# Odd-layer two-by-two block products: moving part of the weight hi/lo split from the vector engine to an accumulating DMA, with the on-chip space rebalanced

A Trainium2 kernel in Tile, reviewed for correctness before it was run.

## The reference

~~~python
import jax, jax.numpy as jnp
from jax import lax
import numpy as np
D_MODEL = 1024
BATCH = 1
SEQ = 512
DEPTH = 2
CHUNK = 64
EPS = 1e-6
A_HEADS = 4
A_WIDTH = D_MODEL
A_HEAD_DIM = A_WIDTH // A_HEADS
CONV_WIDTH = 4
B_HEADS = 8
B_WIDTH = D_MODEL
B_HEAD_DIM = B_WIDTH // B_HEADS
SB_BLOCK = 128
POOL_WINDOWS = (2, 4, 8, 16)
C_GROUPS = len(POOL_WINDOWS)
C_WIDTH = 2 * D_MODEL
C_GROUP_DIM = C_WIDTH // C_GROUPS
N_EVEN = (DEPTH + 1) // 2
N_ODD = DEPTH // 2
EVEN_SPLITS = [A_WIDTH] * 5 + [A_HEADS] * 2 + [B_WIDTH] * 4
EVEN_IN = sum(EVEN_SPLITS)
EVEN_OUT = A_WIDTH + B_WIDTH
ODD_IN = 2 * C_WIDTH
kernel_name = "hybrid_mlstm_stickbreak_pool_trunk"
def rmsnorm(x, g):
    xf = x.astype(jnp.float32)
    y = xf * lax.rsqrt(jnp.mean(xf * xf, axis=-1, keepdims=True) + EPS)
    return y * g.astype(jnp.float32)
def causal_dwconv(x, w):
    K = w.shape[0]
    S = x.shape[1]
    xp = jnp.pad(x, ((0, 0), (K - 1, 0), (0, 0)))
    return sum(xp[:, k:k + S] * w[k].astype(jnp.float32) for k in range(K))
def split_cols(u, sizes):
    idx = list(np.cumsum(sizes)[:-1])
    return jnp.split(u, idx, axis=-1)
def mlstm(q, k, v, ig, lf):
    Bn, S, H, dh = q.shape
    nc = S // CHUNK
    k = k * (dh ** -0.5)
    def chunks4(t):
        return t.reshape(Bn, nc, CHUNK, H, dh).transpose(1, 0, 3, 2, 4)
    def chunks3(t):
        return t.reshape(Bn, nc, CHUNK, H).transpose(1, 0, 3, 2)
    xs = (chunks4(q), chunks4(k), chunks4(v), chunks3(ig), chunks3(lf))
    tri = jnp.tril(jnp.ones((CHUNK, CHUNK), dtype=bool))
    def step(carry, inp):
        C, n, m = carry
        qc, kc, vc, ic, fc = inp
        b = jnp.cumsum(fc, axis=-1)
        Dm = jnp.where(tri, b[..., :, None] - b[..., None, :] + ic[..., None, :], -1e30)
        m_inter = b + m[..., None]
        m_t = jnp.maximum(m_inter, jnp.max(Dm, axis=-1))
        W = jnp.exp(Dm - m_t[..., None])
        Sc = jnp.einsum('bhtd,bhsd->bhts', qc, kc) * W
        s_inter = jnp.exp(m_inter - m_t)
        num = (jnp.einsum('bhts,bhsd->bhtd', Sc, vc)
               + s_inter[..., None] * jnp.einsum('bhvk,bhtk->bhtv', C, qc))
        den = jnp.sum(Sc, axis=-1) + s_inter * jnp.einsum('bhk,bhtk->bht', n, qc)
        h = num / jnp.maximum(jnp.abs(den), jnp.exp(-m_t))[..., None]
        g = b[..., -1]
        a = g[..., None] - b + ic
        m_new = jnp.maximum(g + m, jnp.max(a, axis=-1))
        decay = jnp.exp(g + m - m_new)
        wa = jnp.exp(a - m_new[..., None])
        C_new = decay[..., None, None] * C + jnp.einsum('bhs,bhsv,bhsk->bhvk', wa, vc, kc)
        n_new = decay[..., None] * n + jnp.einsum('bhs,bhsk->bhk', wa, kc)
        return (C_new, n_new, m_new), h
    init = (jnp.zeros((Bn, H, dh, dh), jnp.float32),
            jnp.zeros((Bn, H, dh), jnp.float32),
            jnp.zeros((Bn, H), jnp.float32))
    _, hs = lax.scan(step, init, xs)
    return hs.transpose(1, 0, 3, 2, 4).reshape(Bn, S, H * dh)
def stick_breaking(q, k, v):
    S, dh = q.shape[2], q.shape[3]
    scale = dh ** -0.5
    outs = []
    for blk in range(S // SB_BLOCK):
        q0 = blk * SB_BLOCK
        q1 = q0 + SB_BLOCK
        z = jnp.einsum('bhqd,bhkd->bhqk', q[:, :, q0:q1], k[:, :, :q1]) * scale
        mask = jnp.arange(q1)[None, :] < (q0 + jnp.arange(SB_BLOCK))[:, None]
        log_1mb = jnp.where(mask, jax.nn.log_sigmoid(-z), 0.0)
        after = lax.cumsum(log_1mb, axis=3, reverse=True) - log_1mb
        A = jnp.where(mask, jnp.exp(jax.nn.log_sigmoid(z) + after), 0.0)
        outs.append(jnp.einsum('bhqk,bhkd->bhqd', A, v[:, :, :q1]))
    return jnp.concatenate(outs, axis=2)
def multiscale_pool(p):
    S = p.shape[1]
    cs = jnp.cumsum(p, axis=1)
    cs0 = jnp.pad(cs, ((0, 0), (1, 0), (0, 0), (0, 0)))
    t = jnp.arange(S)
    outs = []
    for g, w in enumerate(POOL_WINDOWS):
        upper = cs0[:, 1:, g]
        lower = jnp.pad(cs0[:, :S + 1 - w, g], ((0, 0), (w - 1, 0), (0, 0)))
        cnt = jnp.minimum(t + 1, w).astype(jnp.float32)
        outs.append((upper - lower) / cnt[None, :, None] - p[:, :, g])
    return jnp.stack(outs, axis=2)
def head_norm(h, g, n_heads):
    Bn, S, W = h.shape
    hh = h.reshape(Bn, S, n_heads, W // n_heads)
    hh = hh * lax.rsqrt(jnp.mean(hh * hh, axis=-1, keepdims=True) + EPS)
    return hh.reshape(Bn, S, W) * g.astype(jnp.float32)
def even_layer(x, pre_g, post_g, w_in, conv_w, b_i, b_f, hn_g, w_out):
    Bn, S, _ = x.shape
    h = rmsnorm(x, pre_g)
    u = h @ w_in.astype(jnp.float32)
    qa, ka, va, oa, za, ia, fa, qb, kb, vb, zb = split_cols(u, EVEN_SPLITS)
    qk = jax.nn.silu(causal_dwconv(jnp.concatenate([qa, ka], axis=-1), conv_w))
    qa, ka = qk[..., :A_WIDTH], qk[..., A_WIDTH:]
    ig = ia + b_i.astype(jnp.float32)
    lf = jax.nn.log_sigmoid(fa + b_f.astype(jnp.float32))
    hs = (Bn, S, A_HEADS, A_HEAD_DIM)
    ha = mlstm(qa.reshape(hs), ka.reshape(hs), va.reshape(hs), ig, lf)
    ha = jax.nn.sigmoid(oa) * ha
    ya = head_norm(ha, hn_g, A_HEADS) * jax.nn.silu(za)
    def heads(t):
        return t.reshape(Bn, S, B_HEADS, B_HEAD_DIM).transpose(0, 2, 1, 3)
    hb = stick_breaking(heads(qb), heads(kb), heads(vb))
    hb = hb.transpose(0, 2, 1, 3).reshape(Bn, S, B_WIDTH)
    yb = hb * jax.nn.silu(zb)
    y = jnp.concatenate([ya, yb], axis=-1) @ w_out.astype(jnp.float32)
    return x + rmsnorm(y, post_g).astype(x.dtype)
def odd_layer(x, pre_g, post_g, w_in, pool_w, pool_scale, w_out):
    Bn, S, _ = x.shape
    h = rmsnorm(x, pre_g)
    u = h @ w_in.astype(jnp.float32)
    p, z = u[..., :C_WIDTH], u[..., C_WIDTH:]
    pooled = multiscale_pool(p.reshape(Bn, S, C_GROUPS, C_GROUP_DIM))
    mixed = jnp.einsum('bsgc,gce->bsge', pooled, pool_w.astype(jnp.float32))
    mixed = mixed.reshape(Bn, S, C_WIDTH) * pool_scale.astype(jnp.float32)
    y = (mixed * jax.nn.silu(z)) @ w_out.astype(jnp.float32)
    return x + rmsnorm(y, post_g).astype(x.dtype)
def setup_inputs(seed: int = 0) -> dict:
    key = jax.random.key(seed)
    ks = jax.random.split(key, 14)
    f32 = jnp.float32
    x = jax.random.normal(ks[0], (BATCH, SEQ, D_MODEL), f32)
    pre_norm_g = 1.0 + 0.02 * jax.random.normal(ks[1], (DEPTH, D_MODEL), f32)
    post_norm_g = 1.0 + 0.02 * jax.random.normal(ks[2], (DEPTH, D_MODEL), f32)
    w_in_ab = jax.random.normal(ks[3], (N_EVEN, D_MODEL, EVEN_IN), f32) * D_MODEL ** -0.5
    conv_qk = jax.random.normal(ks[4], (N_EVEN, CONV_WIDTH, 2 * A_WIDTH), f32) * CONV_WIDTH ** -0.5
    bias_i = 0.1 * jax.random.normal(ks[5], (N_EVEN, A_HEADS), f32)
    bias_f = 3.0 + 3.0 * jax.random.uniform(ks[6], (N_EVEN, A_HEADS), f32)
    head_norm_g = 1.0 + 0.02 * jax.random.normal(ks[7], (N_EVEN, A_WIDTH), f32)
    w_out_ab = jax.random.normal(ks[8], (N_EVEN, EVEN_OUT, D_MODEL), f32) * EVEN_OUT ** -0.5
    w_in_c = jax.random.normal(ks[9], (N_ODD, D_MODEL, ODD_IN), f32) * D_MODEL ** -0.5
    pool_w = jax.random.normal(ks[10], (N_ODD, C_GROUPS, C_GROUP_DIM, C_GROUP_DIM), f32) * C_GROUP_DIM ** -0.5
    pool_scale = 1.0 + 0.1 * jax.random.normal(ks[11], (N_ODD, C_WIDTH), f32)
    w_out_c = jax.random.normal(ks[12], (N_ODD, C_WIDTH, D_MODEL), f32) * C_WIDTH ** -0.5
    return {"x": x, "pre_norm_g": pre_norm_g, "post_norm_g": post_norm_g,
            "w_in_ab": w_in_ab, "conv_qk": conv_qk, "bias_i": bias_i, "bias_f": bias_f,
            "head_norm_g": head_norm_g, "w_out_ab": w_out_ab,
            "w_in_c": w_in_c, "pool_w": pool_w, "pool_scale": pool_scale, "w_out_c": w_out_c}
def reference(x, pre_norm_g, post_norm_g, w_in_ab, conv_qk, bias_i, bias_f, head_norm_g,
              w_out_ab, w_in_c, pool_w, pool_scale, w_out_c):
    for layer in range(DEPTH):
        if layer % 2 == 0:
            e = layer // 2
            x = even_layer(x, pre_norm_g[layer], post_norm_g[layer], w_in_ab[e], conv_qk[e],
                           bias_i[e], bias_f[e], head_norm_g[e], w_out_ab[e])
        else:
            o = layer // 2
            x = odd_layer(x, pre_norm_g[layer], post_norm_g[layer], w_in_c[o], pool_w[o],
                          pool_scale[o], w_out_c[o])
    return x
_drawn_inputs = setup_inputs
def setup_inputs(seed=0):
    import zlib
    import numpy as np
    out = dict(_drawn_inputs(seed))
    spreads = {}
    factors = {'post_norm_g': 2.75, 'bias_i': 8.0, 'head_norm_g': 4.288}
    for name, (base, spread) in spreads.items():
        noise = np.random.default_rng([zlib.crc32(name.encode()), seed]).standard_normal(out[name].shape)
        drawn = base * np.exp(spread * noise) if base else spread * noise
        out[name] = __import__('jax').numpy.asarray(drawn.astype(out[name].dtype))
    for name, factor in factors.items():
        out[name] = (out[name] * factor).astype(out[name].dtype)
    return out
~~~

## The kernel before

This version passed the check below.

~~~python
import concourse.bass as bass
import concourse.tile as tile
from concourse import mybir
from concourse.masks import make_identity
F32 = mybir.dt.float32
F32R = mybir.dt.float32r
AF = mybir.ActivationFunctionType
ALU = mybir.AluOpType
PSUM = bass.MemoryType.PSUM
DRAM = bass.MemoryType.DRAM
NOSYNC = mybir.DependencyInfo(mybir.DependencyClass.NoSync, mybir.DependencyReason.DATA)
P = 128
S = 512
D = 1024
NB = S // P
NWARM = 12
WIDE = 4 * 264
EVEN = tuple(range(8, 16)) + tuple(range(8))
EVEN2 = EVEN[12:] + EVEN[:12]
ODD = tuple(range(16))
ODD2 = ODD[12:] + ODD[:12]
EPS = 1e-6
HA, HB = 4, 8
WINDOWS = (2, 4, 8, 16)
QA, KA, VA, OA, ZA, GI = 0, 1024, 2048, 3072, 4096, 5120
QB, KB, VB, ZB = 5128, 6152, 7176, 8200
ROW = (0, 512, 896, 1152)
EN = 1280
TABLE = {AF.Silu: "silu_and_others", AF.Sigmoid: "sigmoid_and_others",
         AF.Exp: "natural_log_exp_and_others", AF.Ln: "natural_log_exp_and_others",
         AF.Sqrt: "sqrt_and_others"}
def body(nc, tc, x, pre_g, post_g, w_in, conv, b_i, b_f, hn_g, w_out, w_in_c, pool_w,
         pool_scale, w_out_c, out):
    V, A, G, T = nc.vector, nc.scalar, nc.gpsimd, nc.tensor
    base = tc.tile_pool(name="base", bufs=1)
    psum = tc.tile_pool(name="psum", bufs=1, space=PSUM)
    dram = tc.tile_pool(name="dram", bufs=1, space=DRAM)
    with base as base, psum as psum, dram as dram:
        def bank(tag, bufs, name):
            return psum.tile([P, 512], F32, tag=tag, bufs=bufs, name=name)
        def pj(name): return bank("pj", 2, name)
        def sc(name): return bank("sc", 2, name)
        def ac(name): return bank("ac", 2, name)
        def xa(name): return bank("xa", 1, name)
        def xb(name): return bank("xb", 1, name)
        table = {"ins": None, "set": None}
        def link(i):
            if table["ins"] is not None:
                tc.add_manual_dep(i.ins, table["ins"].name, NOSYNC, reason="table order")
            table["ins"] = i.ins
        def act(dst, src, func, **kw):
            if table["set"] != TABLE[func]:
                table["set"] = TABLE[func]
                link(A.preload_act_table_set(TABLE[func]))
            link(A.activation(dst, src, func, **kw))
        def split(src, hi, lo):
            A.activation(hi, src, AF.Copy)
            V.tensor_tensor(lo, src, hi.bitcast(F32), op=ALU.subtract)
        def whl(name):
            return (base.tile([P, WIDE], F32R, tag="wh", bufs=4, name=f"wh_{name}"),
                    base.tile([P, WIDE], F32R, tag="wl", bufs=4, name=f"wl_{name}"))
        def load(parts, a, n, name):
            w32 = base.tile([P, 8 * WIDE // 4], F32, tag="w32", bufs=2, name=f"w32_{name}")
            w = w32[:, :a * n].rearrange("p (a n) -> p a n", a=a)
            for eng, dst, src in parts(w):
                eng.dma_start(dst, src.rearrange("(a p) n -> p a n", p=P))
            return w
        def halves(w, name, into=None):
            a, n = w.shape[1], w.shape[2]
            wh, wl = (t[:, :a * n].rearrange("p (a n) -> p a n", a=a) for t in (into or whl(name)))
            split(w, wh, wl)
            return wh, wl
        def mm3(dst, lhs, rhs, first, last, **kw):
            (ah, al), (bh, bl) = lhs, rhs
            T.matmul(dst, lhsT=ah, rhs=bh, start=first, stop=False, **kw)
            T.matmul(dst, lhsT=ah, rhs=bl, start=False, stop=False, **kw)
            T.matmul(dst, lhsT=al, rhs=bh, start=False, stop=last, **kw)
        hTh = base.tile([P, 8, S], F32R, name="hTh")
        hTl = base.tile([P, 8, S], F32R, name="hTl")
        y32 = base.tile([P, 16, S], F32, name="y32")
        yflat = y32.rearrange("p a n -> p (a n)")
        cT = base.tile([P, NB, HA], F32, name="cT")
        xt0 = [yflat[:, i * D:(i + 1) * D] for i in range(4)]
        xs0 = [yflat[:, (4 + i) * D:(5 + i) * D] for i in range(2)]
        gain0 = yflat[:, 6 * D:7 * D]
        xr = x[0].rearrange("(a p) d -> p a d", p=P)
        for n in range(2):
            nc.sync.dma_start(xt0[0][:, n * 512:n * 512 + 512], xr[:, 0, n * 512:n * 512 + 512])
        nc.sync.dma_start(gain0, pre_g[0].partition_broadcast(P))
        ident = base.tile([P, P], F32, name="ident")
        make_identity(nc, ident)
        warm = xa("warm")
        for i in range(NWARM):
            T.matmul(warm[:, :P], lhsT=ident, rhs=ident, start=True, stop=True)
        ones, neg, tri, mean256 = (base.tile([P, P], F32R, name=n)
                                   for n in ("ones", "neg", "tri", "mean256"))
        one = base.tile([P, P], F32, name="one")
        G.memset(one, 1.0)
        G.tensor_copy(ones, one)
        G.tensor_scalar(neg, one, -1.0, None, op0=ALU.mult)
        G.tensor_scalar(mean256, one, 1.0 / 256.0, None, op0=ALU.mult)
        G.affine_select(one, one, pattern=[[-1, P]], base=0, channel_multiplier=1,
                        compare_op=ALU.is_ge, fill=0.0)
        G.tensor_scalar(tri, one, -1.0, None, op0=ALU.mult)
        eps = base.tile([P, 1], F32, name="eps")
        G.memset(eps, EPS)
        invc = base.tile([P, 16], F32, name="invc")
        for t in range(16):
            G.memset(invc[:, t:t + 1], 1.0 / (t + 1))
        vrow = base.tile([88, P], F32, name="vrow")
        gb = base.tile([4, 2], F32, name="gb")
        vecs = base.tile([P, 88], F32, name="vecs")
        def vectors():
            A.dma_start(vrow[0:64], conv[0].rearrange("k (c p) -> (k c) p", p=P))
            A.dma_start(vrow[64:72], hn_g[0].rearrange("(c p) -> c p", p=P))
            A.dma_start(vrow[72:88], pool_scale[0].rearrange("(c p) -> c p", p=P))
            A.dma_start(gb[:, 0:1], b_i.rearrange("a b -> b a"))
            A.dma_start(gb[:, 1:2], b_f.rearrange("a b -> b a"))
            vps = xa("vps")
            T.transpose(vps[:, :88], vrow, ident[:88, :88])
            V.tensor_copy(vecs, vps[:, :88])
        def cw(k, c): return vecs[:, k * 16 + c:k * 16 + c + 1]
        def hg(c): return vecs[:, 64 + c:65 + c]
        def psc(c): return vecs[:, 72 + c:73 + c]
        def rstd(ss, name):
            q, o = (base.tile([P, 1], F32, tag="rs", bufs=6, name=f"{n}_{name}") for n in "qo")
            act(q, ss, AF.Sqrt, scale=1.0 / D, bias=eps)
            V.reciprocal(o, q)
            return o
        def prenorm(xt, xs, tt, gain, name, parts=1, keep=None):
            ss = base.tile([P, 1], F32, tag="ss", bufs=4, name=f"ss_{name}")
            if parts == 1:
                A.activation(xs, xt, AF.Square, accum_out=ss)
            else:
                s2 = base.tile([P, 2], F32, name=f"s2_{name}")
                for n in range(2):
                    cs = slice(n * 512, n * 512 + 512)
                    A.activation(xs[:, cs], xt[:, cs], AF.Square, accum_out=s2[:, n:n + 1])
                V.tensor_tensor(ss, s2[:, 0:1], s2[:, 1:2], op=ALU.add)
            r = rstd(ss, name)
            for half in range(2):
                hs = slice(half * 512, half * 512 + 512)
                V.scalar_tensor_tensor(xs[:, hs], xt[:, hs], r, gain[:, hs], op0=ALU.mult,
                                       op1=ALU.mult)
                tp = sc(f"tp{half}_{name}")
                for j in range(4):
                    k = half * 4 + j
                    T.transpose(tp[:, j * P:(j + 1) * P], xs[:, k * P:(k + 1) * P], ident)
                dst = (slice(None), slice(half * 4, half * 4 + 4), slice(tt * P, tt * P + P))
                tp = tp.rearrange("p (a n) -> p a n", a=4)
                split(tp, hTh[dst], hTl[dst])
                if keep is not None:
                    A.activation(keep[:, half * 4:half * 4 + 4], tp, AF.Copy)
        def col_load(src, name):
            w = load(lambda t: [(nc.sync, t, src)], 8, 256, name)
            return [lambda i=i: halves(w[:, :, i * P:i * P + P], f"{name}_{i}") for i in range(2)]
        def col_proj(w, ps, n0=0, n1=S):
            for k in range(8):
                mm3(ps[:, n0:n1], (w[0][:, k], w[1][:, k]),
                    (hTh[:, k, n0:n1], hTl[:, k, n0:n1]), k == 0, k == 7)
        def project2(src, name):
            for i, w in enumerate(col_load(src, name)):
                ps = pj(f"ps_{name}_{i}")
                col_proj(w(), ps)
                yield ps
        with tc.tile_pool(name="att", bufs=1) as at:
            def qkt(name): return at.tile([P, S], F32R, tag="qk", bufs=11, name=name)
            def tmp(name): return at.tile([P, S], F32, tag="tmp", bufs=7, name=name)
            def phi(name): return at.tile([P, S], F32R, tag="phi", bufs=4, name=name)
            def plo(name): return at.tile([P, S], F32R, tag="plo", bufs=4, name=name)
            def ozt(name): return at.tile([P, S], F32, tag="oz", bufs=7, name=name)
            def vtile(name):
                return (at.tile([P, NB, 256], F32R, tag="vh", bufs=2, name=f"vh_{name}"),
                        at.tile([P, NB, 256], F32R, tag="vl", bufs=2, name=f"vl_{name}"))
            v01 = [vtile(f"vb{h}") for h in range(2)]
            w01 = []
            def values01(tt):
                ps = pj(f"psv01_{tt}")
                ts = slice(tt * P, tt * P + P)
                for k in range(8):
                    wh, wl = w01[k // 2]
                    mm3(ps, (hTh[:, k, ts], hTl[:, k, ts]), (wh[:, k % 2], wl[:, k % 2]),
                        k == 0, k == 7)
                for h in range(2):
                    split(ps[:, 256 * h:256 * h + 256], v01[h][0][:, tt], v01[h][1][:, tt])
            for tt in range(NB):
                prenorm(xt0[tt], xs0[tt % 2], tt, gain0, f"p0{tt}", 1 if tt else 2)
                if tt == 0:
                    for i in range(2):
                        if i:
                            nc.sync.dma_start(xt0[1], xr[:, 1])
                        w = load(lambda t: [(nc.sync, t[:, 2 * j:2 * j + 2],
                                             w_in[0, 512 * i + 256 * j:512 * i + 256 * j + 256,
                                                  VB:VB + 512]) for j in range(2)], 4, 512, f"v01{i}")
                        w01.extend(halves(w[:, 2 * j:2 * j + 2], f"v01{i}{j}") for j in range(2))
                    for t in range(2, NB):
                        nc.sync.dma_start(xt0[t], xr[:, t])
                else:
                    values01(tt - 1)
            vectors()
            values01(NB - 1)
            gates = at.tile([P, NB, 8], F32, name="gates")
            rdr = dram.tile([4, EN + S], F32, name="rdr")
            def gate_rows():
                def row(off, n): return yflat[0:4, off:off + n]
                def blk(t): return t.rearrange("p (a n) -> p a n", a=NB)
                sb = [blk(row(768 * i, 768)) for i in range(2)]
                mb = [blk(row(1536 + 768 * i, 768)) for i in range(2)]
                f0, ig = row(3072, S), row(3584, S)
                d, m, t1 = blk(f0), blk(ig), mb[1][:, :, 64:]
                rows, en = row(1536, EN), row(0, S)
                ips, fps = sc("ips"), sc("fps")
                for tt in range(NB):
                    T.transpose(ips[0:4, tt * P:tt * P + P], gates[:, tt, 0:4], ident)
                    T.transpose(fps[0:4, tt * P:tt * P + P], gates[:, tt, 4:8], ident)
                V.tensor_scalar(ig, ips[0:4], gb[:, 0:1], None, op0=ALU.add)
                V.tensor_scalar(f0, fps[0:4], gb[:, 1:2], None, op0=ALU.add)
                A.activation(t1, blk(f0), AF.Abs)
                act(t1, t1, AF.Exp, scale=-1.0)
                act(t1, t1, AF.Ln, bias=1.0)
                for t in sb:
                    G.memset(t[:, :, 0:64], 0.0)
                for t in mb:
                    G.memset(t[:, :, 0:64], -1e30)
                V.scalar_tensor_tensor(sb[0][:, :, 64:], blk(f0), 0.0, t1, op0=ALU.min,
                                       op1=ALU.subtract)
                def scan(buf, op):
                    cur = 0
                    for sh in (1, 2, 4, 8, 16, 32, 64):
                        V.tensor_tensor(buf[1 - cur][:, :, 64:], buf[cur][:, :, 64:],
                                        buf[cur][:, :, 64 - sh:192 - sh], op=op)
                        cur = 1 - cur
                    return buf[cur][:, :, 64:]
                b = scan(sb, ALU.add)
                V.tensor_tensor(mb[0][:, :, 64:], blk(ig), b, op=ALU.subtract)
                cr = blk(ig)
                for B in range(NB):
                    V.tensor_scalar(cr[:, B], mb[0][:, B, 64:], b[:, B, 127:128], None, op0=ALU.add)
                cps = sc("cps")
                for B in range(NB):
                    T.transpose(cps[:, 4 * B:4 * B + 4], cr[:, B], ident[:4, :4])
                V.tensor_copy(cT, cps[:, :16].rearrange("p (a n) -> p a n", a=NB))
                mx = scan(mb, ALU.max)
                for B in range(NB):
                    V.scalar_tensor_tensor(m[:, B], mx[:, B], 0.0 if B == 0 else m[:, B - 1, 127:128],
                                           b[:, B], op0=ALU.max, op1=ALU.add)
                V.tensor_tensor(d, b, m, op=ALU.subtract)
                tot = base.tile([4, 1], F32, name="tot")
                V.tensor_tensor(tot, b[:, 1, 127:128], b[:, 2, 127:128], op=ALU.add)
                for s in range(NB):
                    for B in range(s, NB):
                        o = rows[:, ROW[s] + (B - s) * P:ROW[s] + (B - s + 1) * P]
                        if B == s:
                            V.tensor_scalar(o, d[:, B], b[:, B, 127:128], None, op0=ALU.subtract)
                        elif B == s + 1:
                            V.tensor_copy(o, d[:, B])
                        else:
                            t = tot if B == s + 3 else b[:, s + 1, 127:128]
                            V.tensor_scalar(o, d[:, B], t, None, op0=ALU.add)
                nc.sync.dma_start(rdr[:, :EN], rows)
                def floor():
                    act(blk(en), m, AF.Exp, scale=-1.0)
                    nc.sync.dma_start(rdr[:, EN:], en)
                return floor
            def conv_silu(ps, c, name):
                acc, u = ozt(f"cv_{name}"), ozt(f"u_{name}")
                A.activation(u, ps, AF.Copy)
                A.activation(acc, ps, AF.Copy, scale=cw(3, c))
                for j in range(1, 4):
                    V.scalar_tensor_tensor(acc[:, j:], u[:, :S - j], cw(3 - j, c), acc[:, j:],
                                           op0=ALU.mult, op1=ALU.add)
                act(acc, acc, AF.Silu)
                h, l = qkt(f"h_{name}"), qkt(f"l_{name}")
                V.tensor_copy(h, acc)
                V.tensor_tensor(l, acc, h.bitcast(F32), op=ALU.subtract)
                return h, l
            def values(col, name, with_gates=False):
                vh, vl = vtile(name)
                n = 264 if with_gates else 256
                def parts(t):
                    yield nc.sync, t[:, :, :256], w_in[0, :, col:col + 256]
                    if with_gates:
                        yield A, t[:, :, 256:], w_in[0, :, GI:GI + 8]
                w8 = load(parts, 8, n, name)
                w = [halves(w8[:, 4 * j:4 * j + 4], f"{name}{j}") for j in range(2)]
                for tt in range(NB):
                    ps = pj(f"psv_{name}{tt}")
                    for k in range(8):
                        wh, wl = w[k // 4]
                        ts = slice(tt * P, tt * P + P)
                        mm3(ps[:, :n], (hTh[:, k, ts], hTl[:, k, ts]),
                            (wh[:, k % 4], wl[:, k % 4]), k == 0, k == 7)
                    split(ps[:, :256], vh[:, tt], vl[:, tt])
                    if with_gates:
                        V.tensor_copy(gates[:, tt], ps[:, 256:n])
                return vh, vl
            def raw2(col, name):
                out = []
                for i, ps in enumerate(project2(w_in[0, :, col:col + 256], name)):
                    out.append(ozt(f"r_{name}_{i}"))
                    A.activation(out[-1], ps, AF.Copy)
                return out
            def mlstm(h, q, k, v, bc):
                num = [ac(f"num{h}{j}") for j in range(2)]
                den = xa(f"den{h}")
                for si in range(NB):
                    t0 = P * si
                    n0 = min(t0, 256)
                    s = sc(f"s{h}{si}")
                    for j in range(2):
                        mm3(s[:, n0:], tuple(a[:, t0:t0 + P] for a in k[j]),
                            tuple(a[:, n0:] for a in q[j]), j == 0, j == 1)
                    w = tmp(f"w{h}{si}")
                    act(w[:, t0:], bc[:, ROW[si]:ROW[si] + S - t0], AF.Exp,
                        bias=cT[:, si, h:h + 1])
                    V.scalar_tensor_tensor(w[:, t0:], s[:, t0:], 1.0 / 16.0, w[:, t0:],
                                           op0=ALU.mult, op1=ALU.mult)
                    ph, pl = phi(f"ph{h}{si}"), plo(f"pl{h}{si}")
                    if n0 < t0:
                        G.memset(ph[:, n0:t0].bitcast(F32), 0.0)
                        G.memset(pl[:, n0:t0].bitcast(F32), 0.0)
                    split(w[:, t0:], ph[:, t0:], pl[:, t0:])
                    first, last = si == 0, si == NB - 1
                    for j in range(2):
                        mm3(num[j][:, n0:], tuple(a[:, si, j * P:j * P + P] for a in v),
                            (ph[:, n0:], pl[:, n0:]), first, last)
                    if si == 0:
                        total = w
                    else:
                        G.tensor_tensor(total[:, t0:], total[:, t0:], w[:, t0:], op=ALU.add)
                ph, pl = phi(f"dh{h}"), plo(f"dl{h}")
                split(total, ph, pl)
                T.matmul(den, lhsT=ones, rhs=ph, start=True, stop=False)
                T.matmul(den, lhsT=ones, rhs=pl, start=False, stop=True)
                return num, den
            def mlstm_out(h, num, den, bc, o, z):
                dd = tmp(f"dd{h}")
                A.activation(dd, den, AF.Abs)
                V.tensor_tensor(dd, dd, bc[:, EN:], op=ALU.max)
                A.activation(dd, dd, AF.Square, scale=EPS ** 0.5)
                mn = xb(f"mn{h}")
                for j in range(2):
                    act(o[j], o[j], AF.Sigmoid)
                us, squares = [], []
                for j in range(2):
                    us.append(tmp(f"u{h}{j}"))
                    squares.append(tmp(f"u2{h}{j}"))
                    V.tensor_tensor(us[j], num[j], o[j], op=ALU.mult)
                    A.activation(squares[j], us[j], AF.Square)
                V.tensor_tensor(squares[0], squares[0], squares[1], op=ALU.add)
                ph, pl = phi(f"uh{h}"), plo(f"ul{h}")
                split(squares[0], ph, pl)
                T.matmul(mn, lhsT=mean256, rhs=ph, start=True, stop=False)
                T.matmul(mn, lhsT=mean256, rhs=pl, start=False, stop=True)
                V.tensor_tensor(dd, mn, dd, op=ALU.add)
                act(dd, dd, AF.Sqrt)
                V.reciprocal(dd, dd)
                for j in range(2):
                    c = 2 * h + j
                    act(z[j], z[j], AF.Silu)
                    V.scalar_tensor_tensor(us[j], us[j], hg(c), dd, op0=ALU.mult, op1=ALU.mult)
                    V.tensor_tensor(y32[:, c], us[j], z[j], op=ALU.mult)
            KW = dict(skip_group_check=True)
            class Stick:
                def __init__(self, h, q, k, v, vc, o):
                    self.h, self.q, self.k, self.v, self.vc, self.o = h, q, k, v, vc, o
                    self.sp, self.zp = {}, {}
                def scores(self, si, tag):
                    t0 = P * si
                    n0 = min(t0, 256)
                    self.zp[si] = zp = tag(f"z{self.h}{si}")
                    mm3(zp[:, n0:], tuple(a[:, t0:t0 + P] for a in self.k),
                        tuple(a[:, n0:] for a in self.q), True, True)
                    self.sp[si] = a = tmp(f"a{self.h}{si}")
                    A.activation(a[:, t0:], zp[:, t0:], AF.Abs)
                def soft_exp(self, si):
                    a = self.sp[si][:, P * si:]
                    act(a, a, AF.Exp, scale=-1.0)
                def soft_ln(self, si):
                    t0 = P * si
                    a = self.sp[si]
                    act(a[:, t0:], a[:, t0:], AF.Ln, bias=1.0)
                    V.scalar_tensor_tensor(a[:, t0:], self.zp[si][:, t0:], 0.0, a[:, t0:],
                                           op0=ALU.max, op1=ALU.add)
                    G.affine_select(a[:, t0:t0 + P], a[:, t0:t0 + P], pattern=[[1, P]], base=-1,
                                    channel_multiplier=-1, compare_op=ALU.is_ge, fill=0.0)
                def sums(self, si):
                    h, t0 = self.h, P * si
                    p0 = t0 + P
                    zp, sp = self.zp[si], self.sp[si]
                    prev = self.sp.get(si + 1)
                    if si == NB - 1:
                        T.matmul(zp[:, t0:], lhsT=tri[:, :].bitcast(F32), rhs=sp[:, t0:],
                                 start=False, stop=True, **KW)
                        return
                    if si == NB - 2:
                        T.matmul(zp[:, p0:], lhsT=neg[:, :].bitcast(F32), rhs=prev[:, p0:],
                                 start=False, stop=False, **KW)
                    else:
                        rh, rl = phi(f"rh{h}{si}"), plo(f"rl{h}{si}")
                        split(prev[:, p0:], rh[:, p0:], rl[:, p0:])
                        T.matmul(zp[:, p0:], lhsT=neg, rhs=rh[:, p0:], start=False, stop=False, **KW)
                        T.matmul(zp[:, p0:], lhsT=neg, rhs=rl[:, p0:], start=False, stop=False, **KW)
                    sh, sl = phi(f"sh{h}{si}"), plo(f"sl{h}{si}")
                    split(sp[:, t0:], sh[:, t0:], sl[:, t0:])
                    T.matmul(zp[:, t0:], lhsT=tri, rhs=sh[:, t0:], start=False, stop=False, **KW)
                    T.matmul(zp[:, t0:], lhsT=tri, rhs=sl[:, t0:], start=False, stop=True, **KW)
                    if si:
                        V.tensor_tensor(sp[:, p0:], sp[:, p0:], prev[:, p0:], op=ALU.add)
                def weigh(self, si):
                    h, t0 = self.h, P * si
                    n0 = min(t0, 256)
                    own = self.zp[si][:, t0:t0 + P]
                    V.tensor_scalar(own, own, 0.0, None, op0=ALU.min)
                    w = tmp(f"A{h}{si}")
                    act(w[:, t0:], self.zp[si][:, t0:], AF.Exp)
                    G.affine_select(w[:, t0:t0 + P], w[:, t0:t0 + P], pattern=[[1, P]], base=-1,
                                    channel_multiplier=-1, compare_op=ALU.is_ge, fill=0.0)
                    ph, pl = phi(f"Ah{h}{si}"), plo(f"Al{h}{si}")
                    if n0 < t0:
                        G.memset(ph[:, n0:t0].bitcast(F32), 0.0)
                        G.memset(pl[:, n0:t0].bitcast(F32), 0.0)
                    split(w[:, t0:], ph[:, t0:], pl[:, t0:])
                    mm3(self.o[:, n0:], tuple(t[:, si, self.vc:self.vc + P] for t in self.v),
                        (ph[:, n0:], pl[:, n0:]), si == NB - 1, si == 0, **KW)
                def close(self, z):
                    V.tensor_tensor(y32[:, 8 + self.h], self.o, z, op=ALU.mult)
            def stick_pair(pair, tags):
                def first(si, t):
                    for s, tag in zip(pair, t):
                        s.scores(si, tag)
                    for s in pair:
                        s.soft_exp(si)
                    for s in pair:
                        s.soft_ln(si)
                def second(si):
                    for s in pair:
                        s.sums(si)
                    for s in pair:
                        s.weigh(si)
                for si in range(NB - 1, -1, -1):
                    first(si, tags[si % 2])
                    if si < NB - 1:
                        second(si + 1)
                second(0)
            def heads_b(u):
                q, k = [], []
                for j, ps in enumerate(project2(w_in[0, :, QB + 256 * u:QB + 256 * u + 256], f"qb{u}")):
                    q.append((qkt(f"qbh{u}{j}"), qkt(f"qbl{u}{j}")))
                    A.activation(q[j][0], ps, AF.Copy, scale=P ** -0.5)
                    V.scalar_tensor_tensor(q[j][1], ps, P ** -0.5, q[j][0].bitcast(F32),
                                           op0=ALU.mult, op1=ALU.subtract)
                for j, ps in enumerate(project2(w_in[0, :, KB + 256 * u:KB + 256 * u + 256], f"kb{u}")):
                    k.append((qkt(f"kbh{u}{j}"), qkt(f"kbl{u}{j}")))
                    split(ps, *k[j])
                v = v01[u] if u < 2 else values(VB + 256 * u, f"vb{u}", u == 2)
                return [Stick(2 * u + j, q[j], k[j], v, j * P, ac(f"o{2 * u + j}"))
                        for j in range(2)]
            def out_tile(steps, ps, a):
                ends = steps[-1][2]
                for group in ([(s, (n,)) for n in range(2) for s in steps] if ends else
                              [(s, (0, 1)) for s in steps]):
                    ((wh, wl), (yh, yl), last, first), ns = group
                    ta = slice(a * P, a * P + P)
                    for l, r in ((yh, wh), (yh, wl), (yl, wh)):
                        for n in ns:
                            T.matmul(ps[a][n], lhsT=l[:, ta], rhs=r[:, 0, n * 512:n * 512 + 512],
                                     start=(first and l is yh and r is wh), stop=(last and l is yl))
            def y_split(half, c, tiles, name):
                y = [t.rearrange("p (a n) -> p a n", a=2) for t in tiles]
                split(y32[:, c:c + 2, half * 256:half * 256 + 256], y[0], y[1])
                return [(y[0][:, i], y[1][:, i]) for i in range(2)]
            def out_steps(wsrc, half, ps, tiles, name, order, held=None, into=None, ready=None,
                          stag=None, after=None):
                kept, late = {}, []
                for i, c in enumerate(order):
                    if i % 2 == 0:
                        y = ready if i == 0 and ready else y_split(half, c, tiles(f"{name}{half}{c}"), name)
                    w = (held or {}).get(c)
                    if w is None:
                        if i % 2 == 0:
                            w2 = load(lambda t: [(nc.sync, t, wsrc[c * P:c * P + 256])], 2, D,
                                      f"wo_{name}{half}{c}")
                        w = halves(w2[:, c % 2:c % 2 + 1], f"wo_{name}{half}{c}", (into or {}).get(c))
                    if c in (into or {}) or i >= 12:
                        kept[c] = w
                    step = (w, y[c % 2], i == 15, i == 0)
                    if stag is None or i < stag:
                        for a in range(2):
                            out_tile([step], ps, a)
                    else:
                        late.append(step)
                if late:
                    for a in range(2):
                        out_tile(late, ps, a)
                        after(a)
                return kept
            for u in range(HB // 2):
                pair = heads_b(u)
                stick_pair(pair, ((sc, sc), (xa, xb)))
                z = raw2(ZB + 256 * u, f"zb{u}")
                if u == 2:
                    den_floor = gate_rows()
                if u == 3:
                    den_floor()
                for j in range(2):
                    act(z[j], z[j], AF.Silu)
                    pair[j].close(z[j])
            for h in range(HA):
                if h == 0:
                    v = values(VA, "va0")
                q, k = ([conv_silu(ps, co + 2 * h + j, f"{off}_{2 * h + j}") for j, ps in
                         enumerate(project2(w_in[0, :, off + 256 * h:off + 256 * h + 256],
                                            f"qa{off}_{h}"))] for off, co in ((QA, 0), (KA, 8)))
                bc = at.tile([P, EN + S], F32, tag="bc", bufs=1, name=f"bc{h}")
                nc.sync.dma_start(bc, rdr[h].partition_broadcast(P))
                for s in range(NB):
                    t = bc[:, ROW[s]:ROW[s] + P]
                    G.affine_select(t, t, pattern=[[1, P]], base=0, channel_multiplier=-1,
                                    compare_op=ALU.is_ge, fill=-1e30)
                if h:
                    v = values(VA + 256 * h, f"va{h}")
                num, den = mlstm(h, q, k, v, bc)
                o = raw2(OA + 256 * h, f"oa{h}")
                z = raw2(ZA + 256 * h, f"za{h}")
                mlstm_out(h, num, den, bc, o, z)
            ps0 = [[sc("op00"), sc("op01")], [pj("op10"), pj("op11")]]
            held = out_steps(w_out[0], 0, ps0, lambda n: (qkt(f"yh_{n}"), qkt(f"yl_{n}")), "e", EVEN)
        def post(ps, sq, gain, res, dst, name, store=None):
            ss = base.tile([P, 2], F32, tag="ss2", bufs=2, name=f"ss2_{name}")
            for n in range(2):
                cs = slice(n * 512, n * 512 + 512)
                A.activation(sq[:, cs], ps[n], AF.Square, accum_out=ss[:, n:n + 1])
                V.tensor_tensor(dst[:, cs], ps[n], gain[:, cs], op=ALU.mult)
            s1 = base.tile([P, 1], F32, tag="ss", bufs=4, name=f"s1_{name}")
            V.tensor_tensor(s1, ss[:, 0:1], ss[:, 1:2], op=ALU.add)
            r = rstd(s1, f"po_{name}")
            for n in range(2):
                cs = slice(n * 512, n * 512 + 512)
                V.scalar_tensor_tensor(dst[:, cs], dst[:, cs], r, res[:, cs], op0=ALU.mult,
                                       op1=ALU.add)
                if store is not None:
                    nc.sync.dma_start(store[:, cs], dst[:, cs])
        with tc.tile_pool(name="odd", bufs=1) as od:
            def gains(g, name):
                t = big(name)
                nc.sync.dma_start(t, g.partition_broadcast(P))
                return t
            def big(name, dtype=F32): return od.tile([P, D], dtype, tag="big", bufs=8, name=name)
            def ytiles(n):
                return (od.tile([P, S], F32R, tag="phi", bufs=5, name=f"yh_{n}"),
                        od.tile([P, S], F32R, tag="plo", bufs=5, name=f"yl_{n}"))
            ready = y_split(1, EVEN2[0], ytiles("first"), "e")
            xn = od.tile([P, NB, D], F32, name="xn")
            gpo, gpr = gains(post_g[0], "g_post0"), gains(pre_g[1], "g_pre1")
            def finish_even(ps, tt):
                xt = big(f"xe{tt}")
                nc.sync.dma_start(xt, xr[:, tt])
                t = big(f"xse{tt}")
                post(ps, t, gpo, xt, xn[:, tt], f"e{tt}")
                n0 = tt % 2 * P
                prenorm(xn[:, tt], t, tt, gpr, f"p1{tt}", 1,
                        y32[:, tt // 2 * 8:tt // 2 * 8 + 8, n0:n0 + P])
            for a in range(2):
                finish_even(ps0[a], a)
            ps1 = [[xa("op20"), xb("op21")], [ac("op30"), ac("op31")]]
            out_steps(w_out[0], 1, ps1, ytiles, "e", EVEN2, held, None, ready, 14,
                      lambda a: finish_even(ps1[a], 2 + a))
            def quarter(k, n): return y32[:, 8 * n + 4 * k:8 * n + 4 * k + 4, 0:256]
            def hblock(k, n):
                ix = (slice(None), slice(4 * k, 4 * k + 4), slice(256 * n, 256 * n + 256))
                return hTh[ix], hTl[ix]
            hs = {"11": hblock(0, 0), "21": hblock(1, 0), "22": hblock(1, 1)}
            def ws(name): return od.tile([P, 8, P], F32, tag="ws", bufs=3, name=name)
            def hidden_sums():
                raw = {}
                b11, b21, b12, b22 = quarter(0, 0), quarter(1, 0), quarter(0, 1), quarter(1, 1)
                for n in ("d3", "d1", "n2", "t4"):
                    raw[n] = ws(f"raw_{n}").rearrange("p a n -> p (a n)").rearrange("p (a n) -> p a n", a=4)
                    hs[n] = [big(f"{n}{e}", F32R).rearrange("p (a n) -> p a n", a=4) for e in "hl"]
                    if n == "d3":
                        V.tensor_tensor(raw[n], b22, b12, op=ALU.subtract)
                    elif n == "d1":
                        V.tensor_tensor(raw[n], b11, b12, op=ALU.subtract)
                    elif n == "n2":
                        V.scalar_tensor_tensor(raw[n], raw["d3"], -1.0, b11, op0=ALU.mult, op1=ALU.subtract)
                    else:
                        V.scalar_tensor_tensor(raw[n], raw["n2"], -1.0, b21, op0=ALU.mult, op1=ALU.subtract)
                    split(raw[n], *hs[n])
            def strassen2(src, name, dsts, silu=False):
                w = load(lambda t: [(nc.sync, t, src)], 8, 256, name)
                a11, a12, a21, a22 = (w[:, 4 * k:4 * k + 4, m * P:m * P + P]
                                      for m in range(2) for k in range(2))
                sums = [ws(f"ws{i}_{name}") for i in range(2)]
                s1, s2, s3, s4 = sums[0][:, 4:], sums[0][:, :4], sums[1][:, :4], sums[1][:, 4:]
                G.tensor_tensor(s1, a21, a22, op=ALU.add)
                G.tensor_tensor(s2, s1, a11, op=ALU.add)
                G.tensor_tensor(s3, a11, a21, op=ALU.add)
                G.tensor_tensor(s4, a12, s2, op=ALU.add)
                first = halves(w[:, :, :P], f"{name}_a")
                second = halves(sums[0], f"{name}_b")
                third = halves(sums[1], f"{name}_c")
                fourth = halves(a22, f"{name}_d")
                def product(ps, wt, k0, b, start, stop):
                    (wh, wl), (bh, bl) = wt, hs[b]
                    for k in range(4):
                        mm3(ps, (wh[:, k0 + k], wl[:, k0 + k]), (bh[:, k], bl[:, k]),
                            start and k == 0, stop and k == 3, skip_group_check=True)
                def part(i): return od.tile([P, 256], F32, tag="part", bufs=4, name=f"pt{i}_{name}")
                pa, pb, pe = (f(f"ps{n}_{name}")[:, :256] for f, n in ((pj, "a"), (xa, "b"), (xb, "e")))
                t1, t2, t5 = part(1), part(2), part(5)
                product(pa, first, 0, "11", True, True)
                A.activation(t1, pa, AF.Copy)
                product(pb, first, 4, "21", True, True)
                V.tensor_tensor(dsts[0][:, :256], pb, t1, op=ALU.add)
                product(pa, second, 0, "n2", False, True)
                A.activation(t2, pa, AF.Copy)
                product(pe, second, 4, "d1", True, True)
                A.activation(t5, pe, AF.Copy)
                product(pa, third, 0, "d3", False, True)
                V.scalar_tensor_tensor(dsts[1][:, 256:], pa, -1.0, t5, op0=ALU.mult, op1=ALU.subtract)
                product(pe, third, 4, "22", False, True)
                V.tensor_tensor(dsts[0][:, 256:], pe, t2, op=ALU.add)
                product(pa, fourth, 0, "t4", False, True)
                if silu:
                    act(dsts[0], dsts[0], AF.Silu)
                    act(dsts[1][:, 256:], dsts[1][:, 256:], AF.Silu)
                    act(dsts[1][:, :256], pa, AF.Silu, scale=-1.0)
                else:
                    A.activation(dsts[1][:, :256], pa, AF.Copy, scale=-1.0)
            for g, w in enumerate(WINDOWS):
                pooled = []
                cur4 = []
                for j in range(4):
                    c = 4 * g + j
                    cur = od.tile([P, 16 + S], F32, tag="win", bufs=6, name=f"p_{c}")
                    G.memset(cur[:, :16], 0.0)
                    cur4.append(cur)
                wsrc = [w_in_c[0, :, 512 * g + 256 * i:512 * g + 256 * i + 256] for i in range(2)]
                if g == 0:
                    wj = [t() for i in range(2) for t in col_load(wsrc[i], f"p{g}{i}")]
                    for j, n0 in ((j, n0) for n0 in (0, 256) for j in range(4)):
                        ps = pj(f"ps_p{4 * g + j}_{n0}")
                        col_proj(wj[j], ps, n0, n0 + 256)
                        A.activation(cur4[j][:, 16 + n0:16 + n0 + 256], ps[:, n0:n0 + 256], AF.Copy)
                    hidden_sums()
                else:
                    for i in range(2):
                        strassen2(wsrc[i], f"p{g}{i}", [t[:, 16:] for t in cur4[2 * i:2 * i + 2]])
                for j in range(4):
                    c = 4 * g + j
                    cur = cur4[j]
                    p32 = cur[:, 16:]
                    sh = 1
                    while sh < w:
                        nx = od.tile([P, 16 + S], F32, tag="win", bufs=6, name=f"p_{c}_{sh}")
                        if 2 * sh < w:
                            G.memset(nx[:, :16], 0.0)
                        V.tensor_tensor(nx[:, 16:], cur[:, 16:], cur[:, 16 - sh:16 + S - sh],
                                        op=ALU.add)
                        cur, sh = nx, 2 * sh
                    sm = cur[:, 16:]
                    e = w - 1
                    G.tensor_tensor(sm[:, :e], sm[:, :e], invc[:, :e], op=ALU.mult)
                    G.tensor_tensor(sm[:, :e], sm[:, :e], p32[:, :e], op=ALU.subtract)
                    V.scalar_tensor_tensor(sm[:, e:], sm[:, e:], 1.0 / w, p32[:, e:], op0=ALU.mult,
                                           op1=ALU.subtract)
                    ph = od.tile([P, S], F32R, tag="phi", bufs=5, name=f"pph{c}")
                    pl = od.tile([P, S], F32R, tag="plo", bufs=5, name=f"ppl{c}")
                    split(sm, ph, pl)
                    pooled.append((ph, pl))
                sz = []
                for i in range(2):
                    pair = [od.tile([P, S], F32, tag="sz", bufs=4, name=f"sz{4 * g + 2 * i + j}")
                            for j in range(2)]
                    strassen2(w_in_c[0, :, 2048 + 512 * g + 256 * i:2304 + 512 * g + 256 * i],
                              f"z{g}{i}", pair, True)
                    sz.extend(pair)
                w4 = load(lambda t: [(nc.sync, t, pool_w[0, g])], 4, 512, f"pw{g}")
                pw = [halves(w4[:, 2 * i:2 * i + 2], f"pw{g}{i}") for i in range(2)]
                for e in range(4):
                    c = 4 * g + e
                    ps = ac(f"mx{c}")
                    for k in range(4):
                        wh, wl = pw[k // 2]
                        mm3(ps, (wh[:, k % 2, e * P:e * P + P], wl[:, k % 2, e * P:e * P + P]),
                            pooled[k], k == 0, k == 3)
                    V.scalar_tensor_tensor(y32[:, c], ps, psc(c), sz[e], op0=ALU.mult, op1=ALU.mult)
            gpo1 = gains(post_g[1], "g_post1")
            outr = out[0].rearrange("(a p) d -> p a d", p=P)
            def finish_odd(ps, tt):
                t, q = big(f"xo{tt}"), big(f"xq{tt}")
                post(ps, q, gpo1, xn[:, tt], t, f"o{tt}", outr[:, tt])
            ps0 = [[xa("oq00"), xb("oq01")], [sc("oq10"), sc("oq11")]]
            into = {c: tuple(t[:, 2 * i:2 * i + 2].rearrange("p a n -> p (a n)") for t in (hTh, hTl))
                    for i, c in enumerate(ODD[8:12])}
            held = out_steps(w_out_c[0], 0, ps0, ytiles, "o", ODD, into=into)
            for a in range(2):
                finish_odd(ps0[a], a)
            ps1 = [[pj("oq20"), pj("oq21")], [ac("oq30"), ac("oq31")]]
            out_steps(w_out_c[0], 1, ps1, ytiles, "o", ODD2, held, None, None, 12,
                      lambda a: finish_odd(ps1[a], 2 + a))
_INS = ["x", "pre_norm_g", "post_norm_g", "w_in_ab", "conv_qk", "bias_i", "bias_f",
        "head_norm_g", "w_out_ab", "w_in_c", "pool_w", "pool_scale", "w_out_c"]
_OUTS = [((1, 512, 1024), "float32")]
def kernel(**inputs):
    import numpy as _np
    import concourse.bacc as _bacc
    from concourse.bass_utils import run_bass_kernel_spmd as _run
    nc = _bacc.Bacc("TRN2", target_bir_lowering=False, num_devices=1,
                    dynamic_dma_scratch_size=1024)
    arrays, args = {}, []
    for n in _INS:
        a = _np.ascontiguousarray(inputs[n])
        arrays[f"in_{n}"] = a
        args.append(nc.dram_tensor(f"in_{n}", a.shape, mybir.dt.from_np(a.dtype),
                                   kind="ExternalInput").ap())
    for i, (s, d) in enumerate(_OUTS):
        args.append(nc.dram_tensor(f"out_{i}", s, mybir.dt.from_np(_np.dtype(d)),
                                   kind="ExternalOutput").ap())
    with tile.TileContext(nc, schedule_with_timeline_sim=True) as tc:
        body(nc, tc, *args)
    r = _run(nc, [arrays], core_ids=[0])
    return r.results[0]["out_0"]
~~~

## The change

The odd layer splits every fp32 weight block into a rounded high part and a residual low part for three-term matmuls. For the two blocks of weight sums in `strassen2`, the new `halves_dma` writes the negated rounded weight into the low tile and the rounded weight into the high tile, both on the scalar engine. A GpSimd DMA with `accum_op=ALU.add` then adds the original fp32 sums into the low tile, leaving the residual without a vector subtraction. Descriptor scratch grows from 1024 to 2048 bytes per partition, and the `part` tag gives up one 1024-byte buffer to pay for it.

~~~diff
--- before.py
+++ after.py
@@ -586,8 +586,16 @@
                         V.scalar_tensor_tensor(raw[n], raw["d3"], -1.0, b11, op0=ALU.mult, op1=ALU.subtract)
                     else:
                         V.scalar_tensor_tensor(raw[n], raw["n2"], -1.0, b21, op0=ALU.mult, op1=ALU.subtract)
                     split(raw[n], *hs[n])
+            def halves_dma(w, name):
+                n = w.shape[1] * w.shape[2]
+                wh, wl = (t[:, :n] for t in whl(name))
+                w = w.rearrange("p a n -> p (a n)")
+                A.activation(wl, w, AF.Copy, scale=-1.0)
+                A.activation(wh, w, AF.Copy)
+                G.dma_start(wl, w, accum_op=ALU.add)
+                return tuple(t.rearrange("p (a n) -> p a n", n=P) for t in (wh, wl))
             def strassen2(src, name, dsts, silu=False):
                 w = load(lambda t: [(nc.sync, t, src)], 8, 256, name)
                 a11, a12, a21, a22 = (w[:, 4 * k:4 * k + 4, m * P:m * P + P]
                                       for m in range(2) for k in range(2))
@@ -597,17 +605,16 @@
                 G.tensor_tensor(s2, s1, a11, op=ALU.add)
                 G.tensor_tensor(s3, a11, a21, op=ALU.add)
                 G.tensor_tensor(s4, a12, s2, op=ALU.add)
                 first = halves(w[:, :, :P], f"{name}_a")
-                second = halves(sums[0], f"{name}_b")
-                third = halves(sums[1], f"{name}_c")
+                second, third = (halves_dma(t, f"{name}_{n}") for t, n in zip(sums, "bc"))
                 fourth = halves(a22, f"{name}_d")
                 def product(ps, wt, k0, b, start, stop):
                     (wh, wl), (bh, bl) = wt, hs[b]
                     for k in range(4):
                         mm3(ps, (wh[:, k0 + k], wl[:, k0 + k]), (bh[:, k], bl[:, k]),
                             start and k == 0, stop and k == 3, skip_group_check=True)
-                def part(i): return od.tile([P, 256], F32, tag="part", bufs=4, name=f"pt{i}_{name}")
+                def part(i): return od.tile([P, 256], F32, tag="part", bufs=3, name=f"pt{i}_{name}")
                 pa, pb, pe = (f(f"ps{n}_{name}")[:, :256] for f, n in ((pj, "a"), (xa, "b"), (xb, "e")))
                 t1, t2, t5 = part(1), part(2), part(5)
                 product(pa, first, 0, "11", True, True)
                 A.activation(t1, pa, AF.Copy)
@@ -707,9 +714,9 @@
     import numpy as _np
     import concourse.bacc as _bacc
     from concourse.bass_utils import run_bass_kernel_spmd as _run
     nc = _bacc.Bacc("TRN2", target_bir_lowering=False, num_devices=1,
-                    dynamic_dma_scratch_size=1024)
+                    dynamic_dma_scratch_size=2048)
     arrays, args = {}, []
     for n in _INS:
         a = _np.ascontiguousarray(inputs[n])
         arrays[f"in_{n}"] = a
~~~

## The check

The check is the build for the chip, then a run in the instruction-level simulator with its race detector on. The run must end, and the outputs must be finite and agree with the reference within bounds. The ways it can end:

A. it passes
B. a data race: two accesses to the same memory (SBUF, PSUM or DRAM) that nothing orders, a PSUM bank conflict among them
C. a semaphore race: a wait that different increments can meet, or an increment or clear that is not ordered with a wait and can change what the wait sees
D. deadlock or hang: instructions wait on each other for ever, whether the build finds the cycle, the simulator stops, or the run times out
E. NaN or inf turns up in an output or on the way
F. wrong values: finite, but they differ from the reference by more than the check allows
G. a read of memory that was never written or still holds another tile's data, or an access out of bounds
H. the build refuses the kernel: no space, an operand or instruction that the hardware rules do not allow, or a check of the builder such as low-precision accumulation
I. the chip stops the program with an error

## The review, before the run

**Ordering of the low tile.** `A.activation(wl, w, AF.Copy, scale=-1.0)` writes `wl`. `G.dma_start(wl, w, accum_op=ALU.add)` reads and rewrites it, and the matmuls in `product` read it. All three go through the same tracked tile, so the DMA waits for the scalar write and the matmuls wait for the DMA's completion. The whole 1024-element range is initialised before the accumulate, so no NaN fill can enter. No other DMA touches these bytes.

**Source of the DMA.** `sums[i]` is written by `G.tensor_tensor` on the queue that issues the DMA. Issue order alone is not enough there, but the DMA is a tracked reader, so it waits for the Pool results. `s4` reads `s2` before the DMA and nothing later writes `sums`. The `ws` slot (3 buffers, two per call) is released only once the DMA and both activations are done.

**Slots.**
- `wh` and `wl` still take four tiles per call (first, second, third, fourth) in four buffers, in the same program order. Unpacking the generator runs both splits before `fourth`.
- `part` drops to 3. A call makes exactly `t1`, `t2` and `t5`, and the next call's tiles wait only for vector reads that come earlier in the program. No cycle arises.

**Space.** The base pool is about 120,800 bytes per partition.
- The attention pool is about 91,264, so the attention phase is near 212,000.
- The odd pool was about 106,880, so the odd phase was near 227,680 of 229,376 − 1,024 = 228,352.
- Now it is 226,656 against 227,328. The margin of about 670 bytes is unchanged.

**Descriptors.** The source and destination are 128 rows of 4 KiB, contiguous in each partition. The Trainium skill's "DMA: Bandwidth & Descriptors" gives 16-byte descriptors and nine per side per engine for a 128-partition copy. An accumulate may read more, but 2048 bytes is 128 entries. There are 14 calls and 28 such DMAs, and three `ws` buffers bound how many are in flight. Reuse of the source and low tiles also waits for completion, so increments do not pile up.

**Engine rule.** The same page restricts both accumulation and dtype casts in a DMA to GpSimd. Here `w` is F32 and `wl` is F32R, so the transfer is a cast and an accumulate together, issued from the permitted engine. Whether the builder accepts the combination is one doubt.

**Shapes.** `n` is 8 × 128 = 1024, below `WIDE` = 1056. The final `rearrange("p (a n) -> p a n", n=P)` gives `[P, 8, 128]`, so `wh[:, k0 + k]` indexes as before. `second` holds `s2` then `s1`, and `third` holds `s3` then `s4`, as before.

**Numerics, the place that deserves the least trust.** Negation is exact and round-to-nearest is symmetric, so `wl` starts as exactly −hi. If the accumulate adds fp32 `w` to −hi and converts on store, `wl` is the same residual that `split` made.

If the cast rounded `w` to F32R before the add, `wl` would be hi − hi = 0. The low corrections in four of the seven block products' weights would vanish and leave only F32R accuracy in those terms. The careful three-term products suggest the bound might notice. An add in fp32 with conversion at the destination is the more natural reading of accumulate-with-cast, and it is the only one under which the trick is useful.

**PSUM.** The banks, start flags and order of `product` calls are unchanged, so the accumulation state in `pa`, `pb` and `pe` is as in the passing version.

Chances: A 0.64, B 0.04, C 0.02, D 0.03, E 0.01, F 0.13, G 0.01, H 0.11, I 0.01.

Forecast: A

## The result

The version passed the check. It also gave the right result on a Trainium2 chip.

## An earlier try

An earlier version of this change deadlocked:

~~~text
DeadlockException: Deadlock detected!
Tile g_post1_7994 (needed by I-7995, InstDMACopy from kernel.py::547) is waiting for a slot of tag 'big' of pool 'odd' (bufs=8); all of that tag's slots are held by d1h_5718, d1l_5719, d3h_5712, d3l_5713, n2h_5724, n2l_5725, t4h_5730, t4l_5731.
Tile p_4_2_6349 (needed by I-6350, InstTensorTensor from kernel.py::666) is waiting for a slot of tag 'win' of pool 'odd' (bufs=5); all of that tag's slots are held by p_4_1_6346, p_4_6092, p_5_6094, p_6_6096, p_7_6098.
Tile w32_z21_7157 (needed by I-7158, InstDMACopy from kernel.py::66) is waiting for a slot of tag 'w32' of pool 'base' (bufs=2); all of that tag's slots are held by w32_p21_6845, w32_z20_7030.
Tile wh_p21_b_6857 (needed by I-6860, InstActivation from kernel.py::595) is waiting for a slot of tag 'wh' of pool 'base' (bufs=4); all of that tag's slots are held by wh_p20_d_6744, wh_p21_a_6853, wh_pw10_6650, wh_pw11_6654.
Tile wl_p21_b_6858 (needed by I-6859, InstActivation from kernel.py::594) is waiting for a slot of tag 'wl' of pool 'base' (bufs=4); all of that tag's slots are held by wl_p20_d_6745, wl_p21_a_6854, wl_pw10_6651, wl_pw11_6655.
[cut]
~~~

From that version to this one:

~~~diff
--- before.py
+++ after.py
@@ -640,7 +640,7 @@
                 cur4 = []
                 for j in range(4):
                     c = 4 * g + j
-                    cur = od.tile([P, 16 + S], F32, tag="win", bufs=5, name=f"p_{c}")
+                    cur = od.tile([P, 16 + S], F32, tag="win", bufs=6, name=f"p_{c}")
                     G.memset(cur[:, :16], 0.0)
                     cur4.append(cur)
                 wsrc = [w_in_c[0, :, 512 * g + 256 * i:512 * g + 256 * i + 256] for i in range(2)]
@@ -660,7 +660,7 @@
                     p32 = cur[:, 16:]
                     sh = 1
                     while sh < w:
-                        nx = od.tile([P, 16 + S], F32, tag="win", bufs=5, name=f"p_{c}_{sh}")
+                        nx = od.tile([P, 16 + S], F32, tag="win", bufs=6, name=f"p_{c}_{sh}")
                         if 2 * sh < w:
                             G.memset(nx[:, :16], 0.0)
                         V.tensor_tensor(nx[:, 16:], cur[:, 16:], cur[:, 16 - sh:16 + S - sh],
@@ -715,7 +715,7 @@
     import concourse.bacc as _bacc
     from concourse.bass_utils import run_bass_kernel_spmd as _run
     nc = _bacc.Bacc("TRN2", target_bir_lowering=False, num_devices=1,
-                    dynamic_dma_scratch_size=4096)
+                    dynamic_dma_scratch_size=2048)
     arrays, args = {}, []
     for n in _INS:
         a = _np.ascontiguousarray(inputs[n])
~~~

## Which parts matter

Each of these was run through the same check:

- the change without its part at lines 601 to 602 (from `second = halves(sums[0], f"{name}_b")`) of the kernel before: passed the check
- the change without its part at lines 609 to 609 (from `def part(i): return od.tile([P, 256], F32, tag="part", bufs=4, name=f"`) of the kernel before: was refused by the build ("ValueError: Not enough space for pool "odd" with 104.375 kb per partition, max_allocated=0 in MemoryType.SB. There was 103.875 kb per partition left /   Pool allocated at kernel.py:544 /   line 729, in kernel: body(nc, tc, *args)")

## Why

**The earlier try decides the slot question.** With `win` at five buffers, the build reported `p_4_2_6349` waiting while `p_4_1`, `p_4`, `p_5`, `p_6` and `p_7` held every slot.
- Since `c = 4 * g + j`, these names belong to g = 1 (window 4), and the waiter is j = 0 with `sh` = 2.
- In code order the four `cur` tiles come first, then `p_4_1`, then `p_4_2`.
- The waiter is the `V.tensor_tensor(nx[:, 16:], cur[:, 16:], …)` that reads `p_4_1`, so `p_4_1` cannot be released before it runs.
- `p_4` is still needed as `p32`, and `p_5` to `p_7` belong to later trips of j.

That needs six slots. Group 0 (window 2) has one step and fits in five. For windows 8 and 16 the peak is still six, since each older partial sum is free once the next is written.

**The other waits are downstream.** `wh_p21_b` and `wl_p21_b`, first written in `halves_dma`, come after `pw1` in code order. The `pw1` tiles are held for group 1's mixing matmuls, which need the pooled tiles behind `p_4_2`. The new helper appears in the list but does not start the cycle.

**Space.** The run without the `part` reduction was refused: 104.375 kb wanted, 103.875 left. One `part` buffer is 256 × 4 = 1024 bytes, so three give 103.375 kb and a margin of 512 bytes. In the earlier try, the smaller `win` tag (528 × 4 = 2112 bytes) and the smaller `part` tag (1024) made room for 3072 more bytes of scratch. At 2048 the `part` buffer alone pays. Whether 1024 bytes of scratch would also have served is not run.

**Three `part` buffers.** A call makes only `t1`, `t2` and `t5`, and all their readers are vector instructions in that call. The run without the `halves_dma` calls kept three buffers and passed, so the reduction also passes without the DMA split.

**The low tile.** `A.activation(wl, w, AF.Copy, scale=-1.0)` fills all 1024 elements, then `G.dma_start(wl, w, accum_op=ALU.add)` reads and rewrites them, then `product` reads them. Tile tracks each as an access to one tile, and the race detector reported nothing. Without the first write, the accumulate would add to never-written bytes or an earlier tile's. With the scale left positive, the low part would be w + hi. Neither slip was run.

**The weight slots.** `second, third = (halves_dma(t, f"{name}_{n}") …)` runs both splits during unpacking, before `fourth`. Each tag keeps its order: four tiles per call in four buffers. The DMA reads `sums`, not the `w32` tile, so it is not one of that tag's readers.

**Numerics.** Negation is exact, so an fp32 add before conversion gives the residual `split` gave, provided rounding to F32R is symmetric and the DMA's conversion rounds as the vector engine's does. The pass and the chip result show the output within bounds. They do not show the low tile's bits or how far the bound would tolerate a lost correction. The build did accept accumulate with an F32 source and an F32R destination.

## On a chip

A simulator pass alone leaves open how the real DMA engine rounds an accumulate whose destination dtype differs from its source, and how descriptor generation on GpSimd behaves when vector work takes the shared port. The reported run on a Trainium2 chip gave the right result, which speaks for that run but says nothing of timing. The port contention rests on the Trainium skill's "SBUF — State Buffer"; nothing shown settles the rounding bit by bit.

## The review in hindsight

The forecast was right. The deciding steps were tracing the three accesses to `wl` through one tracked tile, and the space count showing that the `part` buffer pays exactly for the larger scratch. The run with that reduction removed confirms the second, and the odd pool's former size of 106,880 bytes equals the tool's 104.375 kb exactly.

There is one small flaw. "The margin of about 670 bytes is unchanged" is right that the margin is unchanged but too large: the tool's numbers give 512. The tool's figures leave about 160 bytes outside the odd pool that the review did not count. This did not matter here, but a change of 600 bytes would have been judged wrongly.

The doubt about accumulate combined with a cast was fairly placed. The build settled its legality. The exact rounding remains unproven, and the review's argument for it was one of likelihood.

## What to carry to other kernels

When a change trades buffers for space, count the live tiles of each tag at the worst trip. In a doubling chain the step's input, its output and any tile kept for a later subtraction are all live together with the tiles waiting their turn. In a deadlock list, look first for a waiter whose own instruction must read a holder; the other entries may only be downstream of it. When descriptor scratch grows, subtract it from the space left for the pools and check the sum to the byte.
